# A change to a kernel

A Trainium2 kernel in raw Bass. Each change is traced through the code before it is run; then its result is given, and at the end why.

## The inputs

From the reference program:

~~~python
D_MODEL = 1024
BATCH = 1
SEQ = 512
DEPTH = 1
D_CONV = D_MODEL
CONV_A_WIDTH = 3
EXPAND = 2
D_INNER = EXPAND * D_MODEL
HEAD_DIM = 64
N_HEADS = D_INNER // HEAD_DIM
N_GROUPS = 4
D_STATE = 128
SSD_CONV_WIDTH = 4
CHUNK = 128
D_XBC = D_INNER + 2 * N_GROUPS * D_STATE
D_FF = 2816
FFN_CONV_WIDTH = 3
N_IN = 2 * D_MODEL + 3 * D_CONV + D_INNER + D_XBC + N_HEADS
EPS = 1e-5
DT_MIN = 1e-3
DT_MAX = 1e-1
HGRN_KDIM = 128
HGRN_VDIM = 128
HGRN_HEADS = D_MODEL // HGRN_KDIM
HGRN_WIDTH = HGRN_HEADS * HGRN_KDIM
GLA_CHUNK = 64
SG_CHUNK = 128
SG_GROUP_CH = 128
SG_GROUPS = D_MODEL // SG_GROUP_CH
SG_WIDTH = SG_GROUPS * SG_GROUP_CH
IN_SPLITS = (HGRN_WIDTH, HGRN_WIDTH, HGRN_WIDTH, HGRN_WIDTH, HGRN_WIDTH,
             SG_WIDTH, SG_WIDTH, SG_WIDTH, D_MODEL, D_MODEL)
IN_WIDTH = 5 * HGRN_WIDTH + 3 * SG_WIDTH + 2 * D_MODEL
RMS_EPS = 1e-6
LN_EPS = 1e-5
LB_FLOOR = 1e-20
_drawn_inputs = setup_inputs
def setup_inputs(seed=0):
    out = dict(first_inputs(seed))
    for name, value in second_inputs(seed + 1).items():
        if name != "x":
            out[name + "_2"] = value
    return out
def setup_inputs(seed=0):
    import zlib
    import numpy as np
    out = dict(_drawn_inputs(seed))
    spreads = {}
    factors = {'ssd_conv_b': 3.712,
     'd_skip': 7.921,
     'ssd_norm_w': 5.303,
     'norm_ffn_w': 3.828,
     'ffn_conv_b': 5.904,
     'gnorm_w_2': 4.373,
     'ln_w_2': 6.084,
     'ln_b_2': 30.778,
     'b_s_2': 2.825}
    for name, (base, spread) in spreads.items():
        noise = np.random.default_rng([zlib.crc32(name.encode()), seed]).standard_normal(out[name].shape)
        drawn = base * np.exp(spread * noise) if base else spread * noise
        out[name] = __import__('jax').numpy.asarray(drawn.astype(out[name].dtype))
    for name, factor in factors.items():
        out[name] = (out[name] * factor).astype(out[name].dtype)
    return out
~~~

## The kernel

This version passes the check below. Parts that the changes do not touch are left out, as marked.

~~~python
from contextlib import ExitStack
import numpy as np
import concourse.bass as bass
from concourse import mybir
P = 128
T = 512
D = 1024
KT = D // P
D_INNER = 2 * D
HEADS = 32
HEAD_DIM = 64
GROUPS = 4
D_STATE = 128
D_XBC = D_INNER + 2 * GROUPS * D_STATE
D_FF = 2816
FT = D_FF // P
NCH = T // P
# ... lines 18 to 27 left out
LOG_SET = "natural_log_exp_and_others"
# ... lines 29 to 33 left out
GATE_A, GATE_S, B_A, C_A, V_A, Z, XBC = np.cumsum([0, D, D, D, D, D, D_INNER]).tolist()
DT = XBC + D_XBC
Q2, FF2, FB2, I2, GA2, U2, V2, GB2, MA2, MB2 = (D * k for k in range(10))
PARAMS = [
    ("norm_mix_w", KT), ("conv_a_w", 3 * KT), ("ssd_conv_w", 4 * D_XBC // P), ("ssd_conv_b", D_XBC // P),
    ("dt_bias", 1), ("a_log", 1), ("d_skip", D_INNER // P), ("ssd_norm_w", D_INNER // P),
    ("norm_ffn_w", KT), ("ffn_conv_w", 3 * FT), ("ffn_conv_b", FT), ("final_norm_w", KT),
    ("norm_w_2", KT), ("lower_bounds_2", 2 * KT), ("gnorm_w_2", 1), ("ln_w_2", KT), ("ln_b_2", KT),
    ("final_norm_w_2", KT),
# ... lines 43 to 48 stand in the diff
        keys += [("conv_c", j), ("conv_v", j), ("conv_b", j)]
# ... lines 50 to 61 stand in the diff
    keys += [("down", j, part) for j in range(KT) for part in range(3)]
    return keys
PROLOGUE = ([("v", j) for j in range(KT)] + [("f", 0), ("b", 0), ("q", 0), ("i", 0), ("u", 0), ("u", 1)])
FILL = [
# ... lines 66 to 75 left out
VISIT = [
# ... lines 77 to 101 left out
NLEV = len(LEVEL_STEP)
# ... lines 103 to 128 left out
def stream():
    keys = first_stream() + PROLOGUE
    for h in range(KT):
        keys += head_blocks(h)
    keys += [("pa", j) for j in range(KT)] + [("out", j) for j in range(KT)]
    return keys
STREAM = stream()
AT = {k: n for n, k in enumerate(STREAM)}
# ... lines 137 to 147 stand in the diff
    ctx = ExitStack()
    with ctx:
        base = [-(-nc.sbuf_base // 64) * 64]
        def place(name, shape, dtype, at):
            return nc.alloc_sbuf_tensor_at(name, shape, dtype, offset=at)
        def fixed(name, shape, dtype):
            size = int(np.prod(shape[1:])) * (1 if dtype == U8 else 4)
            at = base[0]
            base[0] += -(-size // 64) * 64
            return place(name, shape, dtype, at)
        def sem(name):
            return ctx.enter_context(nc.semaphore(name))
# ... lines 160 to 169 left out
        cst = fixed("cst", [P, 5, P], F32)
        ident, ones, upper = cst[:, 0], cst[:, 1], cst[:, 2]
        identR = fixed("identR", [P, P], F32R)
        masks = fixed("masks", [P, len(LEVELS), T], U8)
        tok_at = base[0]
        tok = fixed("tok", [P, 3, NCH, HEADS], F32)
        decay_b = fixed("decay_b", [P, NCH, HEADS], F32)
        acum_at = base[0]
# ... lines 178 to 184 stand in the diff
        sums = fixed("sums", [P, T], F32)
        F = base[0]
        K = 1024
        def pcol(name, k=0):
            return par[:, PCOL[name] + k:PCOL[name] + k + 1]
        M = place("M", [P, KT, T], F32, F)
# ... lines 191 to 193 left out
        Y = place("Y", [P, 2 * KT, T], F32, F + 16 * K)
        m_high = place("m_high", [P, KT, T], F32R, F + 16 * K)
        m_low = place("m_low", [P, KT, T], F32R, F + 32 * K)
        t0 = F + 48 * K
        stage = place("stage", [P, 2, 3, T], F32, t0)
        conv_p = place("conv_p", [P, T], F32, t0 + 12 * K)
# ... lines 200 to 219 stand in the diff
        h1_raw = place("h1_raw", [P, T], F32, F + 88 * K)
        h1_conv = place("h1_conv", [P, T], F32, F + 90 * K)
        h3_raw = place("h3_raw", [P, T], F32, F + 92 * K)
        sq = place("sq", [P, 2, T], F32, F + 96 * K)
        sq_b = place("sq_b", [P, 2, T], F32, F + 100 * K)
        scaled = place("scaled", [P, 2, T], F32, F + 104 * K)
# ... lines 226 to 230 left out
        def here(name, shape, dtype=F32):
            at = zone[0]
# ... lines 233 to 270 left out
        side = ps[ACCS:]
        landed = [sem(f"landed{s}") for s in range(RAW_RING)]
        hi_done, lo_done, block_done = sem("hi_done"), sem("lo_done"), sem("block_done")
        acc_free = [sem(f"acc_free{s}") for s in range(ACCS)]
        s_par, s_cst, s_masks, s_out = sem("s_par"), sem("s_cst"), sem("s_masks"), sem("s_out")
        s_x = [sem(f"s_x{k}") for k in range(KT // 2)]
        vstep, astep = sem("vstep"), sem("astep")
        s_init, s_fin = sem("s_init"), sem("s_fin")
        n_sq, n_odd, n_sum, n_stat, n_root, n_prod = (sem(f"norm_{k}") for k in "sq odd sum stat root prod".split())
        n_scaled, n_high, s_split = sem("norm_scaled"), sem("norm_high"), sem("s_split")
# ... lines 281 to 291 stand in the diff
        lb_a, lb_v = sem("lb_a"), sem("lb_v")
        v_sum, v_cent, v_sq, v_added, v_rstd = (sem(f"ln_{k}") for k in "sum cent sq added rstd".split())
        visit = sem("visit")
        mx_scaled, mx_biased, mx_split = sem("mix_scaled"), sem("mix_biased"), sem("mix_split")
        t_done, t_free, f4_done, f4_free = sem("turn_done"), sem("turn_free"), sem("fourth_done"), sem("fourth_free")
        g_soft, g_log, g_low = sem("gate_soft"), sem("gate_log"), sem("gate_low")
        x_diff, x_exp, x_pair, x_mm, x_put = (sem(f"hg_{k}") for k in "diff exp pair mm put".split())
        e_key, e_tot, e_exp, e_mul = (sem(f"edge_{k}") for k in "key tot exp mul".split())
        o_mm, o_sq, o_rstd, o_taken, ya_split, n_split = (
            sem(k) for k in "o_mm o_sq o_rstd o_taken ya_split n_split".split())
# ... lines 302 to 313 left out
        def bank(key):
            return ps[TILE[key] % ACCS]
        def wait_block(eng, key):
            eng.wait_ge(block_done, AT[key] + 1)
        def wait_taken(eng, key):
            eng.wait_ge(acc_free[TILE[key] % ACCS], TILE[key] // ACCS + 1)
        def give(ins, key):
            ins.then_inc(acc_free[TILE[key] % ACCS], 1)
        def wait_for(eng, s, count):
            if count > 0:
                eng.wait_ge(s, count)
# ... lines 325 to 338 left out
        def _(pe):
            def wblock(key, moving, k0=0, k1=KT, first=0, at=0, start=True, stop=True, ready=None):
                xh, xl = moving
                n = AT[key]
                acc = bank(key)
                if k0 == first:
                    if start:
                        wait_for(pe, acc_free[TILE[key] % ACCS], TILE[key] // ACCS)
                    pe.wait_ge(lo_done, n + 1)
                for k in range(k0, k1):
                    if ready:
                        pe.wait_ge(ready[0], ready[1] + k + 1)
                    for j, (w, x) in enumerate(((w_high[:, n % HI_RING], xh), (w_high[:, n % HI_RING], xl),
                                                (w_low[:, n % RAW_RING], xh))):
                        ins = pe.matmul(acc[:], w[:, k], x[:, at + k],
                                        start=start and k == first and j == 0,
# ... lines 355 to 361 stand in the diff
                xh, xl = moving
                for k in range(KT):
                    pe.wait_ge(ready, base + k + 1)
                    for key in (first, second):
# ... lines 366 to 374 stand in the diff
                        pe.wait_ge(n_sum, summed)
                    pe.matmul(side[part][:], ones, total[:], start=True, stop=False)
                for part, (total, last) in enumerate(((sums, sq), (sums_b, sq_b))[:2 if both else 1]):
                    if part == 0:
                        pe.wait_ge(n_sq, squared)
                    pe.matmul(side[part][:], ones, last[:, (KT - 1) % 2], start=False, stop=True).then_inc(n_stat, 1)
            def turn(use, src, chunks):
                wait_for(pe, t_free, TURN[use])
# ... lines 383 to 388 left out
            U = (u_high, u_low)
# ... lines 390 to 408 left out
            for j in range(3):
                for c in range(NCH):
                    k = j * NCH + c
                    pe.transpose(side[0][:, k * HEADS:(k + 1) * HEADS], dtw[:, j, c * P:(c + 1) * P],
                                 cst[0:HEADS, 0, 0:HEADS])
            pe.matmul(side[1][:, 0:NCH * HEADS], cst[0:HEADS, 1], dsmall[:, 1],
                      start=True, stop=True).then_inc(d_turned, 1)
# ... lines 416 to 489 stand in the diff
            for j in range(FT):
                if j == 0:
                    pair_blocks(("up1", j), ("up3", j), U, s_split, KT)
                else:
                    wblock(("up1", j), U)
                    wblock(("up3", j), U)
            for j in range(KT):
                for part in range(3):
                    k0 = 0 if part < 2 else 3 * KT - FT
                    at = part * KT if part < 2 else FT - KT
                    wblock(("down", j, part), (f_high, f_low), k0=k0, first=k0, at=at, start=part == 0, stop=part == 2,
                           ready=None if j else (f_split, at))
# ... lines 502 to 508 left out
            def level(h, n):
                at = NLEV * h + n
                pe.wait_ge(x_pair, at + 1)
                wait_for(pe, x_put, at - 1)
                for c in range(NCH):
                    cs = slice(c * P, (c + 1) * P)
                    ins = pe.matmul(side[at % 2][:, cs], XL[:, at % 3, 0, cs], XL[:, at % 3, 1, cs], start=True, stop=True)
                ins.then_inc(x_mm, 1)
            def state(h, d):
# ... lines 518 to 534 left out
            def output(h):
# ... lines 536 to 539 left out
                for c in range(NCH):
                    cs = slice(c * P, (c + 1) * P)
# ... lines 542 to 584 left out
            for h in range(KT):
                blocks = head_blocks(h)
                steps = half_steps(h)
                for c, key in enumerate(blocks):
                    moving = (b_high, b_low) if key[0] == "pb" else U
# ... lines 590 to 602 left out
        def _(act):
# ... lines 604 to 610 left out
            def ahead(key):
                high(AT[key] + AHEAD)
            def evac(key, out, func=ACT.Copy, rows=P, **kw):
                wait_block(act, key)
                give(act.activation(out, bank(key)[0:rows], func, **kw), key)
# ... lines 616 to 653 left out
            act.activation(dtw[:, 4], dtw[:, 4], ACT.Ln, bias=1.0).then_inc(d_ln, 1)
            act.activation(dsmall[:, 0, 0:1], par[0:HEADS, PCOL["a_log"]:PCOL["a_log"] + 1], ACT.Exp).then_inc(d_ln, 1)
            act.wait_ge(d_acum, 1)
            act.activation(dtw[:, 2], dtw[:, 2], ACT.Exp).then_inc(d_exp, 1)
            act.activation(dsmall[:, 0, 4:8], dtw[:, 1, P - 1::P], ACT.Exp).then_inc(d_exp, 1)
            for j in range(KT):
                ahead(("gate_a", j))
# ... lines 661 to 700 stand in the diff
                    act.preload_act_table_set(LOG_SET)
                else:
                    square(0, j - 1, X[:, j - 1])
# ... lines 704 to 936 left out
        def _(dve):
# ... lines 938 to 945 left out
            def ahead(key):
                low(AT[key] + AHEAD)
            def split(value, high, lowp, done):
                link(cp(high, value))
                tt(lowp, value, high.bitcast(F32), ALU.subtract).then_inc(done, 1)
            def causal(out, x, taps, bias=None):
                if bias is None:
                    link(ts(out, x, taps[-1], None, ALU.mult))
                else:
                    link(ts(out, x, taps[-1], bias, ALU.mult, ALU.add))
                for s in range(1, len(taps)):
                    ins = stt(out[:, s:], x[:, :T - s], taps[-1 - s], out[:, s:], ALU.mult, ALU.add)
                    if s < len(taps) - 1:
                        link(ins)
                return ins
# ... lines 961 to 992 left out
            for j in range(KT):
                st = stage[:, j % 2]
# ... lines 995 to 1027 left out
            cp(decay_b[:].rearrange("p c h -> p (c h)"), side[1][:, 0:NCH * HEADS]).then_inc(d_tok, 1)
            for j in range(KT):
                key = ("a_out", j)
                ahead(key)
                wait_block(dve, key)
# ... lines 1033 to 1154 stand in the diff
                wait_taken(dve, key)
                dve.sem_inc(x_added, 1)
                if j < 2:
                    return
# ... lines 1159 to 1169 left out
            for j in range(FT):
                ahead(("up1", j))
                wait_taken(dve, ("up1", j))
                taps = [pcol("ffn_conv_w", k * FT + j) for k in range(3)]
# ... lines 1174 to 1292 left out
                def add_square(k):
                    dve.wait_ge(v_sq, k + 1)
                    if k == 1:
                        tt(mixed[:], ln_sq[0], ln_sq[1], ALU.add).then_inc(v_added, 2)
                    elif k:
                        dve.wait_ge(v_added, k)
                        tt(mixed[:], mixed[:], ln_sq[k % 2], ALU.add).then_inc(v_added, 1)
# ... lines 1300 to 1331 left out
            def states(h, d):
                dve.wait_ge(f4_done, FOURTH[("state", h, d)] + 1)
                dve.wait_ge(e_tot, h + 1)
                order = (0, 1, 2) if d == 0 else (2, 1, 0)
                for k, n in enumerate(order):
                    st = side[4][:, n * P:(n + 1) * P]
                    if k == 0:
                        ins = cp(Sd[:, d, n], st)
                    else:
                        c = n if d == 0 else n + 1
                        ins = stt(Sd[:, d, n], Sd[:, d, order[k - 1]], dtot[:, d, c:c + 1], st, ALU.mult, ALU.add)
                    if k < 2:
                        link(ins)
                ins.then_inc(f4_free, 1)
# ... lines 1346 to 1467 left out
    def cut(m, at, k0=0):
        return m[k0 * P:(k0 + KT) * P, at:at + P].reshape(KT, P, P).transpose(1, 0, 2)
    first = dict(conv_c=C_A, conv_v=V_A, conv_b=B_A, gate_a=GATE_A, gate_s=GATE_S, ssd_b=XBC + D_INNER,
                 ssd_c=XBC + D_INNER + GROUPS * D_STATE, ssd_x=XBC, ssd_z=Z)
    second = dict(q=Q2, f=FF2, b=FB2, i=I2, ga=GA2, u=U2, v=V2, gb=GB2, ma=MA2, mb=MB2)
# ... lines 1473 to 1524 left out
~~~

## The check

Each version is built for the chip and then run in the instruction-level simulator with its race detector on. The run must end, and the outputs must be finite and agree with the reference within bounds. A version can fail by a data race, a semaphore race, a deadlock, NaN or inf, wrong values, a read of memory that it has not written, or a refusal by the build. The simulator fills memory that was never written with NaN and refuses most reads of bytes that still belong to an earlier tile.

## Change 1, to the kernel above

~~~diff
--- before.py
+++ after.py
@@ -43,6 +43,23 @@
 ]
 PCOL = dict(zip([n for n, _ in PARAMS], np.cumsum([0] + [c for _, c in PARAMS]).tolist()))
 NPAR = sum(c for _, c in PARAMS)
+SSD_ZONE = []
+for _g in range(GROUPS):
+    SSD_ZONE += [("ssd_b", _g), ("ssd_c", _g)]
+    SSD_ZONE += [("ssd_x", 4 * _g + _j) for _j in range(4)] + [("ssd_z", 4 * _g + _j) for _j in range(4)]
+SSD_ZONE += [("gate_s", _j) for _j in range(KT)]
+TEN = 10
+TAKE = {12: 0, 14: 1, 17: 2, 18: 3}
+S_OUT = [("s_out", 0, 0), ("s_out", 1, 0), ("s_out", 0, 1), ("s_out", 1, 1)]
+S_OUT += [("s_out", _j, _half) for _j in range(2, KT) for _half in range(2)]
+def third_uses():
+    out = []
+    for g in range(GROUPS):
+        if g >= 2:
+            out += [("stat", g - 2)]
+        out += [("b", g), ("cb", g)] + [("x", g, j) for j in range(4)] + [("state", g)]
+    return {k: n for n, k in enumerate(out + [("stat", 2), ("stat", 3)])}
+THIRD = third_uses()
 def first_stream():
     keys = []
     for j in range(KT):
@@ -50,12 +67,7 @@
     keys += [("dt", 0)]
     keys += [("gate_a", j) for j in range(KT)]
     keys += [("a_out", j) for j in range(KT)]
-    for g in range(GROUPS):
-        keys += [("ssd_b", g), ("ssd_c", g)]
-        keys += [("ssd_x", 4 * g + j) for j in range(4)]
-        keys += [("ssd_z", 4 * g + j) for j in range(4)]
-    keys += [("gate_s", j) for j in range(KT)]
-    keys += [("s_out", j, half) for j in range(KT) for half in range(2)]
+    keys += SSD_ZONE + S_OUT
     keys += [("o", j) for j in range(KT)]
     for j in range(FT):
         keys += [("up1", j), ("up3", j)]
@@ -137,11 +149,9 @@
 NBLK = len(STREAM)
 assert len(AT) == NBLK
 def tiles():
-    out, t = {}, -1
+    order, out = {}, {}
     for k in STREAM:
-        if len(k) == 2 or k[2] == 0:
-            t += 1
-        out[k] = t
+        out[k] = order.setdefault(k[:2], len(order))
     return out
 TILE = tiles()
 def build(nc, x_in, wall, par_in, consts_in, masks_in, ws_in, bs_in, spill, out):
@@ -178,7 +188,6 @@
         acum_high = fixed("acum_high", [HEADS, T], F32R)
         acum_low = fixed("acum_low", [HEADS, T], F32R)
         ws_t = place("ws_t", [P, KT, P], F32, acum_at)
-        pick = fixed("pick", [HEADS, 2, HEADS // GROUPS], F32R)
         lbc = fixed("lbc", [P, 6, 2 * KT], F32)
         eps = fixed("eps", [P, 4], F32)
         w_both = fixed("w_both", [P, KT], F32)
@@ -200,20 +209,18 @@
         conv_o = place("conv_o", [P, T], F32, t0 + 14 * K)
         dtw = place("dtw", [HEADS, 8, T], F32, t0 + 22 * K)
         dsmall = place("dsmall", [HEADS, 2, NCH * HEADS], F32, t0 + 38 * K)
-        raw_x = place("raw_x", [P, 2, T], F32, t0)
-        Bc = place("Bc", [P, T], F32, t0 + 4 * K)
-        Cc = place("Cc", [P, T], F32, t0 + 6 * K)
-        Btok = place("Btok", [P, NCH, P], F32, t0 + 8 * K)
-        CBm = place("CBm", [P, NCH, P], F32, t0 + 10 * K)
-        xs = place("xs", [P, 2, T], F32, t0 + 12 * K)
-        xdt = place("xdt", [P, NCH, T], F32, t0 + 16 * K)
-        xdec = place("xdec", [P, NCH - 1, T], F32, t0 + 24 * K)
-        seg = place("seg", [P, 2, T], F32, t0 + 30 * K)
-        cexp = place("cexp", [P, 2, T], F32, t0 + 34 * K)
-        gsum = place("gsum", [P, GROUPS, T], F32, t0 + 38 * K)
-        sig_s = place("sig_s", [P, KT, T], F32, t0)
-        groot = place("groot", [P, GROUPS, T], F32, t0 + 16 * K)
-        y_high = place("y_high", [P, 2 * KT, T], F32R, t0 + 16 * K)
+        y_high = place("y_high", [P, 2 * KT, T], F32R, t0)
+        Bc = place("Bc", [P, T], F32, t0)
+        Cc = place("Cc", [P, 2, T], F32, t0 + 2 * K)
+        CBm = place("CBm", [P, 2, NCH, P], F32, t0 + 6 * K)
+        xdt = place("xdt", [P, NCH, T], F32, t0 + 10 * K)
+        xdec = place("xdec", [P, NCH - 1, T], F32, t0 + 18 * K)
+        seg = place("seg", [P, 2, T], F32, t0 + 24 * K)
+        cexp = place("cexp", [P, 2, T], F32, t0 + 28 * K)
+        zs = place("zs", [P, 4, T], F32, t0 + 32 * K)
+        gsum = place("gsum", [P, GROUPS, T], F32, t0 + 40 * K)
+        Btok = place("Btok", [P, NCH, P], F32, t0 + 48 * K)
+        sig_s = place("sig_s", [P, KT, T], F32, t0 + 48 * K)
         y_low = place("y_low", [P, 2 * KT, T], F32R, act_at)
         f_high = place("f_high", [P, FT, T], F32R, F)
         f_low = place("f_low", [P, FT, T], F32R, F + 44 * K)
@@ -281,11 +288,12 @@
         a_used, a_split = sem("a_used"), sem("a_split")
         d_ln, d_acum, d_exp, d_done, d_turned, d_tok = (
             sem(f"dt_{k}") for k in "ln acum exp done turned tok".split())
-        c_ready, c_used, c_silu = sem("conv_ready"), sem("conv_used"), sem("conv_silu")
-        s_turned, s_cb, s_taken = sem("ssd_turned"), sem("ssd_cb"), sem("ssd_taken")
-        s_scaled, s_pick = sem("ssd_scaled"), sem("ssd_pick")
+        c_tap, c_silu = sem("conv_tap"), sem("conv_silu")
+        s3_done, s3_free, st_done, st_taken, s_scaled = (
+            sem(f"ssd_{k}") for k in "third third_free state state_taken scaled".split())
         s_seg, s_min, s_exp, s_mat, s_y, s_ytaken = (sem(f"ssd_{k}") for k in "seg min exp mat y ytaken".split())
-        g_sq, g_stat, g_root, y_split, m_split = (sem(k) for k in "g_sq g_stat g_root y_split m_split".split())
+        z_done, y_gated, g_sq, g_sum, g_root = (sem(k) for k in "z_done y_gated g_sq g_sum g_root".split())
+        y_normed, y_cast, y_split, m_split = (sem(k) for k in "y_normed y_cast y_split m_split".split())
         f_conv, f_silu, f_used, f_split = (sem(f"mlp_{k}") for k in "conv silu used split".split())
         x_added, x_scaled = sem("x_added"), sem("x_scaled")
         s_ws, s_spill, s_back = sem("s_ws"), sem("s_spill"), sem("s_back")
@@ -355,7 +363,7 @@
                                         stop=stop and k == KT - 1 and j == 2)
                 if k1 == KT:
                     ins.then_inc(block_done, 1)
-            def pair_blocks(first, second, moving, ready, base):
+            def pair_blocks(first, second, moving, ready, base, stop=True, between=None):
                 for key in (first, second):
                     wait_for(pe, acc_free[TILE[key] % ACCS], TILE[key] // ACCS)
                     pe.wait_ge(lo_done, AT[key] + 1)
@@ -366,9 +374,12 @@
                         n = AT[key]
                         for j, (w, x) in enumerate(((w_high[:, n % HI_RING], xh), (w_high[:, n % HI_RING], xl),
                                                     (w_low[:, n % RAW_RING], xh))):
-                            ins = pe.matmul(bank(key)[:], w[:, k], x[:, k], start=k == 0 and j == 0, stop=k == KT - 1 and j == 2)
+                            ins = pe.matmul(bank(key)[:], w[:, k], x[:, k], start=k == 0 and j == 0,
+                                            stop=stop and k == KT - 1 and j == 2)
                         if k == KT - 1:
                             ins.then_inc(block_done, 1)
+                    if between and k == KT // 2:
+                        between()
             def stat(summed, squared, both=False):
                 for part, (total, last) in enumerate(((sums, sq), (sums_b, sq_b))[:2 if both else 1]):
                     if part == 0:
@@ -416,74 +427,84 @@
             pe.wait_ge(a_split, KT)
             for j in range(KT):
                 wblock(("a_out", j), (a_high, a_low))
-            def ssd_group(g):
-                turned = [8 * g]
-                def turn_ssd(src, silu):
-                    pe.wait_ge(c_silu, 6 * g + silu + 1)
-                    wait_for(pe, s_taken, turned[0])
-                    for c in range(NCH):
-                        ins = pe.transpose(side[3][:, c * P:(c + 1) * P], src[:, c * P:(c + 1) * P], ident)
-                    ins.then_inc(s_turned, 1)
-                    turned[0] += 1
-                def seg_rows(h):
-                    wait_for(pe, s_exp, 16 * g + 2 * h - 2)
-                    for n, part in enumerate((acum_high, acum_low)):
-                        ins = pe.matmul(side[h % 2][:], pick[:, g % 2, h:h + 1].to_broadcast([HEADS, P]), part[:],
-                                        start=n == 0, stop=n == 1)
-                    ins.then_inc(s_seg, 1)
-                def head_y(h):
-                    rows = slice(HEAD_DIM * (h % 2), HEAD_DIM * (h % 2) + HEAD_DIM)
-                    hs = slice(h * HEAD_DIM, (h + 1) * HEAD_DIM)
-                    if h % 2 == 0:
-                        wait_for(pe, s_ytaken, 4 * g + h // 2)
-                    pe.wait_ge(s_mat, 16 * g + 2 * h + 2)
-                    for c in range(NCH):
-                        cs = slice(c * P, (c + 1) * P)
-                        ins = pe.matmul(side[2][rows, cs], xdt[:, c, hs], seg[:, h % 2, cs], start=True, stop=c == 0)
-                        if c:
-                            ins = pe.matmul(side[2][rows, cs], xdec[:, c - 1, hs], cexp[:, h % 2, cs],
-                                            start=False, stop=True)
-                    ins.then_inc(s_y, 1)
-                wblock(("ssd_b", g), U)
-                wblock(("ssd_c", g), U)
-                wblock(("ssd_x", 4 * g), U)
-                turn_ssd(Bc, 0)
+            def third(use):
+                wait_for(pe, s3_free, THIRD[use])
+                return side[3]
+            def turn_ssd(use, src, silu):
+                pe.wait_ge(c_silu, silu + 1)
+                bank3 = third(use)
+                for c in range(NCH):
+                    ins = pe.transpose(bank3[:, c * P:(c + 1) * P], src[:, c * P:(c + 1) * P], ident)
+                ins.then_inc(s3_done, 1)
+            def products(g):
                 pe.wait_ge(c_silu, 6 * g + 2)
-                wait_for(pe, s_ytaken, 4 * g)
+                bank3 = third(("cb", g))
                 for c in range(NCH):
                     cs = slice(c * P, (c + 1) * P)
-                    ins = pe.matmul(side[2][:, cs], Bc[:, cs], Cc[:, cs], start=True, stop=True)
-                ins.then_inc(s_cb, 1)
-                for j in range(4):
-                    wblock(("ssd_x", 4 * g + j + 1) if j < 3 else ("ssd_z", 4 * g), U)
-                    turn_ssd(xs[:, j % 2], 2 + j)
-                pe.wait_ge(s_pick, g + 1)
-                seg_rows(0)
-                seg_rows(1)
+                    ins = pe.matmul(bank3[:, cs], Bc[:, cs], Cc[:, g % 2, cs], start=True, stop=True)
+                ins.then_inc(s3_done, 1)
+            def new_states(g):
+                pe.wait_ge(s_scaled, 4 * g + 4)
+                pe.wait_ge(s3_free, THIRD[("b", g)] + 1)
                 for c in range(NCH - 1):
-                    pe.wait_ge(s_scaled, 4 * g + 4)
-                    wait_for(pe, s_taken, turned[0])
-                    pe.matmul(side[3][:], Btok[:, c], xdec[:, c], start=True, stop=True).then_inc(s_turned, 1)
-                    turned[0] += 1
-                for j in range(3):
-                    wblock(("ssd_z", 4 * g + j + 1), U)
-                    for h in (2 * j, 2 * j + 1):
-                        head_y(h)
-                    for h in (2 * j + 2, 2 * j + 3):
-                        seg_rows(h)
-                for h in (6, 7):
-                    head_y(h)
-            for g in range(GROUPS):
-                ssd_group(g)
-            for g in range(GROUPS):
-                pe.wait_ge(g_sq, GROUPS)
-                pe.matmul(side[g][:], ones, gsum[:, g], start=True, stop=True).then_inc(g_stat, 1)
-            for j in range(KT):
-                wblock(("gate_s", j), U)
-            for j in range(KT):
-                for half in range(2):
-                    wblock(("s_out", j, half), (y_high, y_low), at=half * KT, start=half == 0, stop=half == 1,
-                           ready=None if j else (y_split, half * KT))
+                    if c == 0:
+                        pe.matmul(third(("state", g))[:], Btok[:, c], xdec[:, c], start=True, stop=True).then_inc(s3_done, 1)
+                    else:
+                        wait_for(pe, s_ytaken, 4 * (g - 1) + 2 + c)
+                        pe.matmul(side[2 * c][:], Btok[:, c], xdec[:, c], start=True, stop=True).then_inc(st_done, 1)
+            def seg_rows(g, h):
+                n = 8 * g + h
+                wait_for(pe, s_exp, 2 * n - 2)
+                for k, part in enumerate((acum_high, acum_low)):
+                    ins = pe.matmul(side[h % 2][:], identR[0:HEADS, n:n + 1].to_broadcast([HEADS, P]), part[:],
+                                    start=k == 0, stop=k == 1)
+                ins.then_inc(s_seg, 1)
+            def head_y(g, h):
+                n, j = 8 * g + h, h // 2
+                rows = slice(HEAD_DIM * (h % 2), HEAD_DIM * (h % 2) + HEAD_DIM)
+                hs = slice(h * HEAD_DIM, (h + 1) * HEAD_DIM)
+                if h % 2 == 0:
+                    if j < 2:
+                        pe.wait_ge(st_taken, 2 * g + 2)
+                    else:
+                        pe.wait_ge(s_ytaken, 4 * g + j - 1)
+                pe.wait_ge(s_mat, 2 * n + 2)
+                y = side[2 if j % 2 == 0 else 4]
+                for c in range(NCH):
+                    cs = slice(c * P, (c + 1) * P)
+                    ins = pe.matmul(y[rows, cs], xdt[:, c, hs], seg[:, h % 2, cs], start=True, stop=c == 0)
+                    if c:
+                        ins = pe.matmul(y[rows, cs], xdec[:, c - 1, hs], cexp[:, h % 2, cs],
+                                        start=False, stop=True)
+                ins.then_inc(s_y, 1)
+            def group_sum(g):
+                pe.wait_ge(g_sum, 3 * g + 3)
+                pe.matmul(third(("stat", g))[:], ones, gsum[:, g], start=True, stop=True).then_inc(s3_done, 1)
+            def after(g, i):
+                if 10 <= i <= 17:
+                    head_y(g, i - 10)
+                if 8 <= i <= 15:
+                    seg_rows(g, i - 8)
+                if i == 2:
+                    turn_ssd(("b", g), Bc, 6 * g)
+                if i == 3:
+                    products(g)
+                if 4 <= i <= 7:
+                    turn_ssd(("x", g, i - 4), Y[:, 4 * g + i - 4], 6 * g + 2 + i - 4)
+                if i == 8:
+                    new_states(g)
+                if i == 20:
+                    group_sum(g)
+            for n, key in enumerate(SSD_ZONE):
+                wblock(key, U)
+                for g in range(GROUPS):
+                    after(g, n - TEN * g)
+            pair_blocks(("s_out", 0, 0), ("s_out", 1, 0), (y_high, y_low), y_split, 0, stop=False,
+                        between=lambda: group_sum(GROUPS - 1))
+            for key in S_OUT[2:]:
+                half = key[2]
+                wblock(key, (y_high, y_low), at=half * KT, start=half == 0, stop=half == 1,
+                       ready=(y_split, KT) if key[1] == 0 else None)
             for j in range(KT):
                 wblock(("o", j), (m_high, m_low), ready=None if j else (m_split, 0))
             stat(KT - 1, KT // 2 + KT)
@@ -661,40 +682,106 @@
                 evac(("gate_a", j), M[:, j], ACT.Sigmoid)
             for j in range(KT):
                 ahead(("a_out", j))
-            def ssd_group(g):
-                def silu(e):
-                    act.wait_ge(c_ready, 6 * g + e + 1)
-                    t = (Bc[:], Cc[:], xs[:, 0], xs[:, 1], xs[:, 0], xs[:, 1])[e]
-                    act.activation(t, t, ACT.Silu).then_inc(c_silu, 1)
-                def head(h):
-                    act.wait_ge(s_seg, 8 * g + h + 1)
-                    wait_for(act, s_y, 8 * g + h - 1)
-                    act.activation(cexp[:, h % 2], side[h % 2][:], ACT.Exp).then_inc(s_exp, 1)
-                    act.wait_ge(s_min, 8 * g + h + 1)
-                    act.activation(seg[:, h % 2], seg[:, h % 2], ACT.Exp).then_inc(s_exp, 1)
-                keys = ([("ssd_b", g), ("ssd_c", g)] + [("ssd_x", 4 * g + j) for j in range(4)]
-                        + [("ssd_z", 4 * g + j) for j in range(4)])
-                for c, key in enumerate(keys):
-                    ahead(key)
-                    if 1 <= c <= 6:
-                        silu(c - 1)
-                    wait_for(act, c_used, 10 * g + c - 1)
-                    evac(key, raw_x[:, c % 2], ACT.Copy if c < 6 else ACT.Silu)
-                    if c >= 6:
-                        head(2 * (c - 6))
-                        head(2 * (c - 6) + 1)
-            for g in range(GROUPS):
-                ssd_group(g)
-            for g in range(GROUPS):
-                act.wait_ge(g_stat, g + 1)
-                act.activation(groot[:, g], side[g][:], ACT.Sqrt, scale=1.0 / (D_INNER // GROUPS),
-                               bias=eps[:, 0:1]).then_inc(g_root, 1)
-            for j in range(KT):
-                ahead(("gate_s", j))
-                evac(("gate_s", j), sig_s[:, j], ACT.Sigmoid)
-            for j in range(KT):
-                for half in range(2):
-                    ahead(("s_out", j, half))
+            table = [""]
+            def roots_table():
+                if table[0] != LOG_SET:
+                    act.preload_act_table_set(LOG_SET)
+                    table[0] = LOG_SET
+            def conv_place(g, e):
+                return (Bc[:], Cc[:, g % 2])[e] if e < 2 else Y[:, 4 * g + e - 2]
+            def conv_key(g, e):
+                return (("ssd_b", g), ("ssd_c", g))[e] if e < 2 else ("ssd_x", 4 * g + e - 2)
+            def first_tap(g, e):
+                xt = g + (2 * KT if e == 0 else 2 * KT + GROUPS) if e < 2 else 4 * g + (e - 2)
+                wait_block(act, conv_key(g, e))
+                if e == 0 and g:
+                    act.wait_ge(s3_done, THIRD[("cb", g - 1)] + 1)
+                if e == 1 and g > 1:
+                    act.wait_ge(s_mat, 16 * (g - 1))
+                act.activation(conv_place(g, e), bank(conv_key(g, e))[:], ACT.Identity,
+                               scale=pcol("ssd_conv_w", xt + 3 * (D_XBC // P)),
+                               bias=pcol("ssd_conv_b", xt)).then_inc(c_tap, 1)
+            def conv_silu(g, e):
+                wait_taken(act, conv_key(g, e))
+                act.activation(conv_place(g, e), conv_place(g, e), ACT.Silu).then_inc(c_silu, 1)
+                table[0] = "silu"
+            def head_exp(g, h):
+                n = 8 * g + h
+                roots_table()
+                act.wait_ge(s_seg, n + 1)
+                wait_for(act, s_y, n - 1)
+                act.activation(cexp[:, h % 2], side[h % 2][:], ACT.Exp).then_inc(s_exp, 1)
+                act.wait_ge(s_min, n + 1)
+                act.activation(seg[:, h % 2], seg[:, h % 2], ACT.Exp).then_inc(s_exp, 1)
+            def group_square(g, j):
+                act.wait_ge(y_gated, 4 * g + j + 1)
+                act.activation(zs[:, j] if j else gsum[:, g], Y[:, 4 * g + j], ACT.Square).then_inc(g_sq, 1)
+            def group_root(g):
+                roots_table()
+                act.wait_ge(s3_done, THIRD[("stat", g)] + 1)
+                act.activation(gsum[:, g], side[3][:], ACT.Ln, scale=1.0 / (D_INNER // GROUPS),
+                               bias=eps[:, 0:1]).then_inc(s3_free, 1)
+                act.wait_ge(s3_free, THIRD[("stat", g)] + 1)
+                act.activation(gsum[:, g], gsum[:, g], ACT.Exp, scale=-0.5).then_inc(g_root, 1)
+            def gate_z(g, j):
+                if g:
+                    if j:
+                        act.wait_ge(g_sum, 3 * (g - 1) + j)
+                    else:
+                        act.wait_ge(y_gated, 4 * (g - 1) + 1)
+                wait_block(act, ("ssd_z", 4 * g + j))
+                ins = act.activation(zs[:, j], bank(("ssd_z", 4 * g + j))[:], ACT.Silu)
+                give(ins, ("ssd_z", 4 * g + j))
+                table[0] = "silu"
+            def beside(g, i):
+                if i == 3:
+                    act.wait_ge(s3_done, THIRD[("b", g)] + 1)
+                    if g:
+                        act.wait_ge(st_done, 2 * g)
+                    act.activation(Btok[:].rearrange("p c t -> p (c t)"), side[3][:], ACT.Copy).then_inc(s3_free, 1)
+                if i - 1 in TAKE:
+                    group_square(g, TAKE[i - 1])
+                if 9 <= i <= 16:
+                    head_exp(g, i - 9)
+                if i == 21:
+                    group_root(g)
+                if 7 <= i <= 10:
+                    gate_z(g, i - 7)
+            for n, key in enumerate(SSD_ZONE):
+                ahead(key)
+                own, e = n // TEN, n % TEN - 1
+                if own < GROUPS and 0 <= e < 6:
+                    first_tap(own, e)
+                for g in range(GROUPS):
+                    beside(g, n - TEN * g)
+                if key[0] == "gate_s" and key[1] > 0:
+                    if key[1] == 1:
+                        act.wait_ge(st_done, 2 * GROUPS)
+                    evac(("gate_s", key[1] - 1), sig_s[:, key[1] - 1], ACT.Sigmoid)
+                    table[0] = "sigmoid"
+                if own < GROUPS and 0 <= e < 6:
+                    conv_silu(own, e)
+            def cast_y(k):
+                act.wait_ge(y_normed, k + 1)
+                if k == 0:
+                    act.wait_ge(s_y, HEADS)
+                act.activation(y_high[:, k], Y[:, k], ACT.Copy).then_inc(y_cast, 1)
+            for m, key in enumerate(S_OUT):
+                ahead(key)
+                if m == 0:
+                    for k in range(2):
+                        cast_y(k)
+                    group_square(GROUPS - 1, 3)
+                    for k in range(2, 8):
+                        cast_y(k)
+                    evac(("gate_s", KT - 1), sig_s[:, KT - 1], ACT.Sigmoid)
+                    table[0] = "sigmoid"
+                if m == 1:
+                    for k in range(8, 12):
+                        cast_y(k)
+                    group_root(GROUPS - 1)
+                    for k in range(12, 16):
+                        cast_y(k)
             for j in range(KT):
                 ahead(("o", j))
                 if j == 0:
@@ -1033,122 +1120,132 @@
                 wait_taken(dve, ("gate_a", j))
                 give(tt(M[:, j], M[:, j], bank(key)[:], ALU.mult), key)
             dve.wait_ge(d_tok, 1)
-            def ssd_group(g):
-                taken = [8 * g]
-                def conv(e, key):
-                    xt = g + (2 * KT if e == 0 else 2 * KT + GROUPS) if e < 2 else 4 * g + (e - 2)
-                    out = (Bc[:], Cc[:], xs[:, 0], xs[:, 1], xs[:, 0], xs[:, 1])[e]
-                    wait_taken(dve, key)
-                    taps = [pcol("ssd_conv_w", xt + k * (D_XBC // P)) for k in range(4)]
-                    link(causal(out, raw_x[:, e % 2], taps, pcol("ssd_conv_b", xt)))
-                    dve.sem_inc(c_used, 1)
-                    dve.sem_inc(c_ready, 1)
-                def took(ins):
-                    ins.then_inc(s_taken, 1)
-                    taken[0] += 1
-                    dve.wait_ge(s_taken, taken[0])
-                def turned():
-                    dve.wait_ge(s_turned, taken[0] + 1)
-                def take_x(j):
-                    dve.wait_ge(c_silu, 6 * g + 2 + j + 1)
-                    link(ts(Y[:, 4 * g + j], xs[:, j % 2], pcol("d_skip", 4 * g + j), None, ALU.mult))
-                    turned()
-                    src = side[3][:].rearrange("p (c h d) -> p c h d", c=NCH, d=HEAD_DIM)
-                    for which, dst, n in ((2, xdec, NCH - 1), (0, xdt, NCH)):
-                        for c in range(n):
-                            h0 = 8 * g + 2 * j
-                            ins = tt(dst[:, c, j * P:(j + 1) * P].rearrange("p (h d) -> p h d", d=HEAD_DIM),
-                                     src[:, c], tok[:, which, c, h0:h0 + 2].rearrange("p (h o) -> p h o", o=1).to_broadcast([P, 2, HEAD_DIM]),
-                                     ALU.mult)
-                            if which == 2 and c == n - 1:
-                                ins.then_inc(s_scaled, 1)
-                    took(ins)
-                def head(h):
-                    dve.wait_ge(s_exp, 16 * g + 2 * h + 1)
-                    wait_for(dve, s_y, 8 * g + h - 1)
-                    for c in range(NCH):
-                        cs = slice(c * P, (c + 1) * P)
-                        ins = ts(seg[:, h % 2, cs], side[h % 2][:, cs], tok[:, 1, c, 8 * g + h:8 * g + h + 1], 0.0, ALU.subtract, ALU.min)
-                    ins.then_inc(s_min, 1)
-                    tt(cexp[:, h % 2], cexp[:, h % 2], Cc[:], ALU.mult).then_inc(s_mat, 1)
-                    dve.wait_ge(s_exp, 16 * g + 2 * h + 2)
-                    tt(seg[:, h % 2], seg[:, h % 2], CBm[:].rearrange("p c t -> p (c t)"), ALU.mult).then_inc(s_mat, 1)
-                def take_y(j):
-                    dve.wait_ge(s_y, 8 * g + 2 * j + 2)
-                    y = Y[:, 4 * g + j]
-                    tt(y, y, side[2][:], ALU.add).then_inc(s_ytaken, 1)
-                    dve.wait_ge(s_ytaken, 4 * g + j + 1)
-                    wait_taken(dve, ("ssd_z", 4 * g + j))
-                    z = raw_x[:, j % 2]
-                    link(tt(y, y, z, ALU.mult))
-                    link(tt(z, y, y, ALU.mult))
-                    if j == 0:
-                        ins = cp(gsum[:, g], z)
-                    else:
-                        ins = tt(gsum[:, g], gsum[:, g], z, ALU.add)
-                    ins.then_inc(c_used, 1)
-                    dve.wait_ge(c_used, 10 * g + 6 + j + 1)
-                keys = ([("ssd_b", g), ("ssd_c", g)] + [("ssd_x", 4 * g + j) for j in range(4)]
-                        + [("ssd_z", 4 * g + j) for j in range(4)])
-                for c, key in enumerate(keys):
-                    ahead(key)
-                    if c == 0:
-                        wait_for(dve, s_y, 8 * g)
-                        cp(pick[:, g % 2], identR[0:HEADS, 8 * g:8 * g + 8].bitcast(F32)).then_inc(s_pick, 1)
-                    if 4 <= c <= 6:
-                        take_x(c - 4)
-                    if c < 6:
-                        conv(c, key)
-                    if c == 2:
-                        turned()
-                        took(cp(Btok[:].rearrange("p c t -> p (c t)"), side[3][:]))
-                        dve.wait_ge(s_cb, g + 1)
-                        link(tt(CBm[:], side[2][:].rearrange("p (c t) -> p c t", c=NCH),
-                                cst[:, 2:3].to_broadcast([P, NCH, P]), ALU.mult))
-                    if c == 6:
-                        take_x(3)
-                        for k in range(NCH - 1):
-                            turned()
-                            st = xdec[:, k]
-                            if k == 0:
-                                took(cp(st, side[3][:]))
-                                continue
-                            w = decay_b[:, k, 8 * g:8 * g + 8]
-                            link(tt(st.rearrange("p (h d) -> p h d", d=HEAD_DIM),
-                                    xdec[:, k - 1].rearrange("p (h d) -> p h d", d=HEAD_DIM),
-                                    w.rearrange("p (h o) -> p h o", o=1).to_broadcast([P, 8, HEAD_DIM]), ALU.mult))
-                            took(tt(st, st, side[3][:], ALU.add))
-                    if c >= 6:
-                        head(2 * (c - 6))
-                        head(2 * (c - 6) + 1)
-                        if c >= 7:
-                            take_y(c - 7)
-                take_y(3)
-                dve.sem_inc(g_sq, 1)
-            for g in range(GROUPS):
-                ssd_group(g)
-            for j in range(KT):
-                ahead(("gate_s", j))
-                g = j // 2
-                if j % 2 == 0:
-                    dve.wait_ge(g_root, g + 1)
-                    link(dve.reciprocal(groot[:, g], groot[:, g]))
-                for k in (2 * j, 2 * j + 1):
-                    link(stt(Y[:, k], Y[:, k], pcol("ssd_norm_w", k), groot[:, g], ALU.mult, ALU.mult))
-            wait_block(dve, ("gate_s", KT - 1))
-            for k in range(2 * KT):
-                split(Y[:, k], y_high[:, k], y_low[:, k], y_split)
-            dve.wait_ge(y_split, 2 * KT)
-            for j in range(KT):
-                ahead(("s_out", j, 0))
-                key = ("s_out", j, 1)
+            def conv(g, e):
+                key = (("ssd_b", g), ("ssd_c", g))[e] if e < 2 else ("ssd_x", 4 * g + e - 2)
+                xt = g + (2 * KT if e == 0 else 2 * KT + GROUPS) if e < 2 else 4 * g + (e - 2)
+                out = (Bc[:], Cc[:, g % 2])[e] if e < 2 else Y[:, 4 * g + e - 2]
+                dve.wait_ge(c_tap, 6 * g + e + 1)
+                for s in range(1, 4):
+                    ins = stt(out[:, s:], bank(key)[:, :T - s], pcol("ssd_conv_w", xt + (3 - s) * (D_XBC // P)),
+                              out[:, s:], ALU.mult, ALU.add)
+                    if s < 3:
+                        link(ins)
+                give(ins, key)
+            def take_x(g, j):
+                dve.wait_ge(s3_done, THIRD[("x", g, j)] + 1)
+                if g:
+                    dve.wait_ge(s_y, 8 * (g - 1) + 2 * j + 2)
+                src = side[3][:].rearrange("p (c h d) -> p c h d", c=NCH, d=HEAD_DIM)
+                h0 = 8 * g + 2 * j
+                for which, dst, n in ((2, xdec, NCH - 1), (0, xdt, NCH)):
+                    ins = tt(dst[:, 0:n, j * P:(j + 1) * P].rearrange("p c (h d) -> p c h d", d=HEAD_DIM), src[:, 0:n],
+                             tok[:, which, 0:n, h0:h0 + 2].rearrange("p c (h o) -> p c h o", o=1).to_broadcast([P, n, 2, HEAD_DIM]),
+                             ALU.mult)
+                    ins.then_inc(s_scaled if which == 2 else s3_free, 1)
+            def states(g):
+                heads = slice(8 * g, 8 * g + 8)
+                dve.wait_ge(s3_done, THIRD[("state", g)] + 1)
+                cp(xdec[:, 0], side[3][:]).then_inc(s3_free, 1)
+                dve.wait_ge(s3_free, THIRD[("state", g)] + 1)
+                for k in range(1, NCH - 1):
+                    dve.wait_ge(st_done, 2 * g + k)
+                    link(tt(xdec[:, k].rearrange("p (h d) -> p h d", d=HEAD_DIM),
+                            xdec[:, k - 1].rearrange("p (h d) -> p h d", d=HEAD_DIM),
+                            decay_b[:, k, heads].rearrange("p (h o) -> p h o", o=1).to_broadcast([P, 8, HEAD_DIM]), ALU.mult))
+                    tt(xdec[:, k], xdec[:, k], side[2 * k][:], ALU.add).then_inc(st_taken, 1)
+                    dve.wait_ge(st_taken, 2 * g + k)
+            def differences(g, h):
+                n = 8 * g + h
+                dve.wait_ge(s_seg, n + 1)
+                wait_for(dve, s_y, n - 1)
+                for c in range(NCH):
+                    cs = slice(c * P, (c + 1) * P)
+                    ins = ts(seg[:, h % 2, cs], side[h % 2][:, cs], tok[:, 1, c, n:n + 1], 0.0, ALU.subtract, ALU.min)
+                ins.then_inc(s_min, 1)
+            def into_c(g, h):
+                dve.wait_ge(s_exp, 2 * (8 * g + h) + 1)
+                tt(cexp[:, h % 2], cexp[:, h % 2], Cc[:, g % 2], ALU.mult).then_inc(s_mat, 1)
+            def into_cb(g, h):
+                dve.wait_ge(s_exp, 2 * (8 * g + h) + 2)
+                tt(seg[:, h % 2], seg[:, h % 2], CBm[:, g % 2].rearrange("p c t -> p (c t)"), ALU.mult).then_inc(s_mat, 1)
+            def take_y(g, j):
+                dve.wait_ge(s_y, 8 * g + 2 * j + 2)
+                y = Y[:, 4 * g + j]
+                stt(y, y, pcol("d_skip", 4 * g + j), side[2 if j % 2 == 0 else 4][:], ALU.mult, ALU.add).then_inc(s_ytaken, 1)
+                dve.wait_ge(s_ytaken, 4 * g + j + 1)
+                wait_taken(dve, ("ssd_z", 4 * g + j))
+                tt(y, y, zs[:, j], ALU.mult).then_inc(y_gated, 1)
+            def add_square(g, j):
+                dve.wait_ge(g_sq, 4 * g + j + 1)
+                if j > 1:
+                    dve.wait_ge(g_sum, 3 * g + j - 1)
+                tt(gsum[:, g], gsum[:, g], zs[:, j], ALU.add).then_inc(g_sum, 1)
+            def norm_row(k):
+                dve.wait_ge(g_root, k // 4 + 1)
+                dve.wait_ge(y_gated, k + 1)
+                stt(Y[:, k], Y[:, k], pcol("ssd_norm_w", k), gsum[:, k // 4], ALU.mult, ALU.mult).then_inc(y_normed, 1)
+            def beside(g, i):
+                if 10 <= i <= 17:
+                    into_cb(g, i - 10)
+                if 9 <= i <= 16:
+                    differences(g, i - 9)
+                    into_c(g, i - 9)
+                if i in TAKE:
+                    take_y(g, TAKE[i])
+                if i == 4:
+                    dve.wait_ge(s3_done, THIRD[("cb", g)] + 1)
+                    tt(CBm[:, g % 2], side[3][:].rearrange("p (c t) -> p c t", c=NCH),
+                       cst[:, 2:3].to_broadcast([P, NCH, P]), ALU.mult).then_inc(s3_free, 1)
+                    dve.wait_ge(s3_free, THIRD[("cb", g)] + 1)
+                if 5 <= i <= 8:
+                    take_x(g, i - 5)
+                if i == 9:
+                    states(g)
+                if 1 <= i <= 6:
+                    conv(g, i - 1)
+                if i - 1 in TAKE and TAKE[i - 1]:
+                    add_square(g, TAKE[i - 1])
+                rows = {27: (0, 1), 28: (2, 3)} if g < 2 else {22: (0,), 23: (1,), 25: (2,), 26: (3,)}
+                for k in rows.get(i, ()):
+                    norm_row(4 * g + k)
+            for n, key in enumerate(SSD_ZONE):
                 ahead(key)
-                wait_block(dve, key)
-                give(tt(sums[:], sig_s[:, j], bank(key)[:], ALU.mult), key)
-                wait_taken(dve, key)
-                link(tt(M[:, j], M[:, j], sums[:], ALU.add))
-                split(M[:, j], m_high[:, j], m_low[:, j], m_split)
-                dve.wait_ge(m_split, j + 1)
+                for g in range(GROUPS):
+                    beside(g, n - TEN * g)
+            def split_y(k):
+                dve.wait_ge(y_cast, k + 1)
+                tt(y_low[:, k], Y[:, k], y_high[:, k].bitcast(F32), ALU.subtract).then_inc(y_split, 1)
+            last = GROUPS - 1
+            for m, key in enumerate(S_OUT):
+                if m == 0:
+                    take_y(last, 3)
+                ahead(key)
+                if m == 0:
+                    wait_block(dve, ("gate_s", KT - 1))
+                    for k in range(4):
+                        split_y(k)
+                    add_square(last, 3)
+                    for k in range(4, 8):
+                        split_y(k)
+                if m == 1:
+                    for k in range(8, 12):
+                        split_y(k)
+                    norm_row(12)
+                    for k in range(12, 16):
+                        if k < 15:
+                            norm_row(k + 1)
+                        split_y(k)
+                    dve.wait_ge(y_split, 2 * KT)
+                if key[2] == 0 or key[1] == 0:
+                    continue
+                for j in (0, 1) if key[1] == 1 else (key[1],):
+                    done = ("s_out", j, 1)
+                    wait_block(dve, done)
+                    give(tt(sums[:], sig_s[:, j], bank(done)[:], ALU.mult), done)
+                    wait_taken(dve, done)
+                    link(tt(M[:, j], M[:, j], sums[:], ALU.add))
+                    split(M[:, j], m_high[:, j], m_low[:, j], m_split)
+                    dve.wait_ge(m_split, j + 1)
             def residual(n, j, key, x, both=False):
                 wait_block(dve, key)
                 give(tt(x[:, j], x[:, j], bank(key)[:], ALU.add), key)
~~~

### Trace

1. Hunks in order.
 - Constants: adds `SSD_ZONE`, `TEN = 10`, `TAKE = {12: 0, 14: 1, 17: 2, 18: 3}`, `S_OUT`, `THIRD`.
 - `first_stream` and `tiles`: the SSD keys come from those lists; tiles are numbered by `k[:2]`.
 - SBUF: drops `pick`, `raw_x`, `xs`, `groot`; adds `zs`; re-places `y_high`, `Bc`, `Cc`, `CBm`, `xdt`, `xdec`, `seg`, `cexp`, `gsum`, `Btok`, `sig_s`.
 - Semaphores: new `c_tap`, `s3_done`, `s3_free`, `st_done`, `st_taken`, `y_gated`, `g_sum`, `y_normed`, `y_cast`.
 - `pair_blocks`: gains `stop` and `between`.
 - PE: `ssd_group` becomes `after(g, i)`, with `side[3]` as a shared bank, `side[2]`/`side[4]` for y and states, and a paired start of `s_out`.
 - ACT: first conv tap, SiLU, squares and roots go into `beside`, then casts over `S_OUT`.
 - DVE: `beside(g, i)` plus a tail over `S_OUT`.

2. Tiles. `order.setdefault(k[:2], len(order))` gives `("s_out", 0)` and `("s_out", 1)` consecutive tiles, and each second half maps to the same tile. `("s_out", 0, 1)` has `start=False`, so it makes no `acc_free` wait and adds onto its open group. The two groups lie in different accumulator banks; the Trainium skill's PSUM page says a first matmul clears bits only over its own bank, so neither group loses its partial sum.

3. Does the shared bank `side[3]` hand over one use at a time? `third(use)` waits for `s3_free` at `THIRD[use]`. Group 0 has b=0, cb=1, x=2..5, state=6. Frees come one per use: ACT copies `Btok`, DVE takes `CBm`, four `xdt` writes, the state copy. For g=2 the list starts with `("stat", 0)` at 14, then b at 15. PE issues `group_sum(0)` at n=20 and turns b of group 2 at n=22. The order agrees, and the count closes it.

4. Banks `side[2]` and `side[4]`. `new_states(g)` writes them after `s_ytaken >= 4*(g-1)+2+c`, so 4g-1 for c=1 and 4g for c=2, which covers rows j=2 and j=3 of the previous group. `head_y` for j<2 waits for `st_taken` 2g+2; for j=2 and 3 it waits for `s_ytaken` 4g+1 and 4g+2. Every overwrite has its read behind a counted wait.

5. SBUF overlays. `y_high` takes 32K from t0, over `Bc`, `Cc`, `CBm`, `xdt`, `xdec`, `seg` and `cexp`; the first `cast_y` waits `s_y >= HEADS`, after PE's last read. `zs` begins at t0+32K and `gsum` at t0+40K, outside it. `sig_s` covers `Btok`, guarded by `act.wait_ge(st_done, 2 * GROUPS)`.

6. Now the schedule's length. `SSD_ZONE` has 4 × (2+4+4) = 40 keys plus 8 `gate_s`, so n runs 0..47. Each engine calls its helper with i = n − 10g. The last i is therefore 47 for g=0, 37 for g=1, 27 for g=2, and 17 for g=3.

7. A middle group, g=1. DVE takes y at i=12, 14, 17, 18 for j=0..3. ACT squares when `i - 1 in TAKE`, so at i=13, 15, 18, 19. DVE adds at i=15, 18, 19 for j=1, 2, 3. Group 1 reaches i=19 at n=29, inside the loop. Its `g_sq` ends at 8 and `g_sum` at 6.

8. Could the step from 14 to 17 stall a middle group? `gate_z(g+1, 2)` runs on ACT at i=19 of group g and needs `g_sum` 3g+2, made by `add_square(g, 2)` on DVE at i=18 from ACT's square at i=18. The loop over g ascends, so ACT's `group_square(g, 3)` at i=19 also precedes that `gate_z`. `gate_z(g+1, 3)` at i=20 needs 3g+3, made at i=19. `head_y(g, 6)` at i=16 needs `s_ytaken` 4g+2, from the take at i=14. No cycle for g=0..2.

9. Last group, g=3, with i at most 17. PE's `head_y(3, 7)` at i=17 falls on n=47 and is issued. DVE takes j=0, 1, 2 at i=12, 14, 17, so `take_y(3, 2)` runs at n=47. ACT's square for j=2 needs i=18, which is n=48 and does not exist. DVE's `add_square(3, 2)` also needs i=18.

10. Does the tail supply them? On ACT at m=0 it has `group_square(GROUPS - 1, 3)` only; on DVE at m=0 `take_y(last, 3)` and `add_square(last, 3)` only. Nothing in `S_OUT` on either engine names j=2 of group 3. The tail supplies the missing j=3 items, not j=2.

11. Counts at that point. `g_sq` holds 12 from groups 0..2, plus j=0 and j=1 of group 3 (14), plus the tail's j=3 (15). `add_square(3, 3)` runs `dve.wait_ge(g_sq, 4 * g + j + 1)`, which is 16. `g_sq` is incremented only in `group_square`, so it stops at 15. The following wait `g_sum >= 3*3+3-1` = 11 would also fail: `g_sum` is 9 plus `add_square(3, 1)`, so 10.

12. Who else stops? DVE is held before `split_y(4)`, so `y_split` stays at 4. PE in `pair_blocks` waits for 5 at k=4 and never reaches `between`. `group_sum(3)` would need `g_sum` 12 anyway. ACT finishes m=0, as `cast_y(7)` needs only rows already normed, then stops in m=1 at the latest, in `group_root(3)` on `s3_done`. No printed instruction can raise `g_sq`.

13. Remaining places. DVE's convolution reads one PSUM operand with an SBUF output, within the one-PSUM-input rule of the skill's PSUM page; GpSimd is not given PSUM. `norm_row` for group 2 falls at i=22..26, inside 27, and for group 3 it is in the tail. In-place `Y` updates wait for `s_ytaken`, then `y_gated`, then `y_normed`. `AHEAD` and the ring depths are left out, so nothing rests on them.

14. Weighing. The missing square and add for row 2 of the last group are certain on every schedule, because the loop bound is static. No ordering gap was found before that point. The forecast is a hang in the `s_out` start, with DVE waiting for `g_sq` 16 while it stands at 15.

Verdict before the run: it deadlocks (chance of passing: 3 in 100).

### Result

The version failed with a data race.

~~~text
PsumBankConflict: PSUM bank conflict (core 0): DVE READ(bank3) and the earlier Activation READ(bank3) both use PSUM bank 3, partitions 0-31, and nothing orders them: the earlier instruction is Activation instruction #122 and engine DVE is only synchronized with Activation instructions through #121.
Prior Instruction I-9835 : ACT Activation wait:S[ssd_seg]>=1 out=[dt.float32@cexp_87_set:[[1024, 128], [1, 512]]] in=[dt.float32@bank3_set:[[512, 128], [1, 512]], 0, 1, 0] func=ActivationFunctionType.Exp  update:S[ssd_exp]++1
Current Instruction I-12548 : DVE TensorScalarPtr wait:S[ssd_seg]>=1 out=[dt.float32@seg_86_set:[[1024, 128], [1, 128]]] in=[dt.float32@bank3_set:[[512, 128], [1, 128]], dt.float32@tok_59_set+128:[[384, 128], [1, 1]], 0] op0=AluOpType.subtract reverse0=False op1=AluOpType.min reverse1=False apply_transpose=False is_tensor_scalar_addr=False is_scalar_tensor_tensor=False is_tensor_tensor_scan=False negate_second_output=False 
~~~

## Trying a fix

Activation's read of bank 3 is the `cexp` exponential in `head_exp`; the DVE read is the `ts` in `differences`. Both wait only for `ssd_seg` >= 1, so nothing orders two engines reading `side[0]`. The change set this off: its `dve.wait_ge(s_seg, n + 1)` replaced the old wait for the first exponential, `s_exp` at 16g+2h+1. With n = 8g+h that count is 2n+1. ACT waits for `s_min` only after that exponential, so restoring the count makes no cycle. Trace steps 9 to 12 hold as well: `17: 2` in `TAKE` puts the last group's square and add at i=18, beyond its last i=17, and the tail omits them. `head_y(g, 5)` comes at i=15, so 16 suits the row, as every other take follows its odd head by one step.

~~~diff
--- before.py
+++ after.py
@@ -50,5 +50,5 @@
 SSD_ZONE += [("gate_s", _j) for _j in range(KT)]
 TEN = 10
-TAKE = {12: 0, 14: 1, 17: 2, 18: 3}
+TAKE = {12: 0, 14: 1, 16: 2, 18: 3}
 S_OUT = [("s_out", 0, 0), ("s_out", 1, 0), ("s_out", 0, 1), ("s_out", 1, 1)]
 S_OUT += [("s_out", _j, _half) for _j in range(2, KT) for _half in range(2)]
@@ -1157,5 +1157,5 @@
             def differences(g, h):
                 n = 8 * g + h
-                dve.wait_ge(s_seg, n + 1)
+                dve.wait_ge(s_exp, 2 * n + 1)
                 wait_for(dve, s_y, n - 1)
                 for c in range(NCH):
~~~

The wait for `s_exp` 2n+1 puts the DVE read after ACT's read and, through ACT's `s_seg` wait, after PE's writes. With row 2 taken at 16, the last group squares and adds it at i=17, n=47, so the tail finds `g_sq` 16 and `g_sum` 12. The earlier take needs `s_y` 8g+6, which PE supplies at i=15. The remaining risk is a third fault hidden so far, perhaps in overlays or left-out lines. Chance of passing: 86 in 100.

The patched version passed the check.

The run shows no race or hang left under this check; neither hunk was run alone, and the patched version was not run on a chip. The patch cures both faults, giving up only the overlap of the two bank reads and row 2's take at 17; adding the row in the tail is another place. "the tail finds `g_sq` 16 and `g_sum` 12" is inexact: the loop leaves `g_sq` at 15 and `g_sum` at 11, and the tail's own square and add make them 16 and 12.

## Why change 1 failed

Two engines may not use one PSUM bank and quadrant at once, even if both only read. The passing kernel met this with `dve.wait_ge(s_exp, 16 * g + 2 * h + 1)` in `head`.

A chip would be at risk too: the Trainium skill's PSUM page says that ScalarE reads against VectorE reads raise `PSUM_COLLISION` and mostly return wrong data.

The second fault's rule: enough increments to reach a wait's count must come from code that runs and does not itself depend on that wait.

The trace in hindsight. No step visited `side[0]` and `side[1]`. Step 3 took `side[3]`, step 4 took `side[2]` and `side[4]`, and step 14 then said "No ordering gap was found before that point", although these two banks had not been checked. The trace did not ask whether two readers of one bank need an order. Setting `head_exp` beside `differences` would have shown the same count on both engines. Step 1 also misplaces two calls: on ACT the loop over `SSD_ZONE` itself calls `first_tap` and `conv_silu`, not `beside`; the forecast does not rest on this.

Steps 9 to 12 recount correctly: `g_sq` stops at 15 against 16, and `g_sum` at 10 against 11. That hang is a second fault by the code, which the patched version removes, but no run met it, since the race in group 0 comes first. The forecast in step 14 therefore names the wrong failure.

To carry over. When a change shortens a wait to let two engines start on the same PSUM bank and quadrant, check that the removed count did not also keep their accesses apart, reads against reads included. List every bank with all its readers and writers, not only the banks whose use is new.
